# A change to a kernel

A Trainium2 kernel in raw Bass. Each change is traced through the code before it is run; then its result is given, and at the end why.

## The inputs

From the reference program:

~~~python
D_MODEL = 1024
BATCH = 1
SEQ = 512
DEPTH = 2
CHUNK = 64
Q_BLOCK = 128
HEAD_DIM = 64
D_MIX = D_MODEL
A_HEADS = 6
A_LEFT_CHUNKS = 8
A_REL_MAX = 128
A_NUM_REL = CHUNK + A_REL_MAX
B_HEADS = 5
IDX_HEADS = 8
IDX_DIM = 32
TOPK_MAX = 256
C_HEADS = 5
C_Q_RANK = 384
C_KV_RANK = 256
C_NOPE = 64
C_ROPE = 32
C_V = 64
D_FF = 2816
ROPE_THETA = 10000.0
EPS = 1e-6
NEG = -1e30
A_W = A_HEADS * HEAD_DIM
B_W = B_HEADS * HEAD_DIM
C_W = C_HEADS * C_V
IN_SIZES = (A_W, A_W, A_W, B_W, B_W, B_W, IDX_HEADS * IDX_DIM, IDX_DIM, IDX_HEADS,
            C_Q_RANK, C_KV_RANK, C_ROPE)
D_IN = 3 * A_W + 3 * B_W + IDX_HEADS * IDX_DIM + IDX_DIM + IDX_HEADS + C_Q_RANK + C_KV_RANK + C_ROPE
DEPTH_2 = 1
N_MEM = 256
FOX_HEADS = D_MODEL // HEAD_DIM
FOX_W = FOX_HEADS * HEAD_DIM
SB_HEADS = D_MODEL // HEAD_DIM
SB_W = SB_HEADS * HEAD_DIM
LRU_W = D_MODEL
LRU_BLOCKS = D_MODEL // HEAD_DIM
LRU_BW = LRU_W // LRU_BLOCKS
LRU_CONV = 4
LRU_C = 8.0
MEM_HEADS = 4
MEM_W = MEM_HEADS * MEM_HD
def setup_inputs(seed=0):
    out = dict(first_inputs(seed))
    for name, value in second_inputs(seed + 1).items():
        if name != "x":
            out[name + "_2"] = value
    return out
def setup_inputs(seed=0):
    import zlib
    import numpy as np
    out = dict(_drawn_inputs(seed))
    spreads = {}
    factors = {'ffn1_norm': 3.017,
     'mix_norm': 2.918,
     'a_rel_bias': 4.658,
     'c_q_norm': 8.0,
     'c_kv_norm': 8.0,
     'ffn2_norm': 3.848,
     'attn_norm_g_2': 6.161,
     'mem_norm_g_2': 8.0,
     'fox_q_norm_g_2': 8.0,
     'fox_k_norm_g_2': 8.0,
     'lru_conv_b_2': 4.781,
     'lru_b_a_2': 46.94,
     'lru_b_x_2': 40.879,
     'mem_q_norm_g_2': 8.0,
     'mem_k_norm_g_2': 8.0,
     'b_gate_2': 29.943,
     'ffn_norm_g_2': 14.202,
     'ffn_conv_b_2': 40.447}
    for name, (base, spread) in spreads.items():
        noise = np.random.default_rng([zlib.crc32(name.encode()), seed]).standard_normal(out[name].shape)
        drawn = base * np.exp(spread * noise) if base else spread * noise
        out[name] = __import__('jax').numpy.asarray(drawn.astype(out[name].dtype))
    for name, factor in factors.items():
        out[name] = (out[name] * factor).astype(out[name].dtype)
    return out
~~~

## The kernel

This version passes the check below. Parts that the changes do not touch are left out, as marked.

~~~python
from contextlib import ExitStack
import numpy as np
import concourse.bass as bass
from concourse import mybir
F32 = mybir.dt.float32
F32R = mybir.dt.float32r
ACT = mybir.ActivationFunctionType
ALU = mybir.AluOpType
P = 128
S = 512
D = 1024
KT = D // P
TT = S // P
# ... lines 14 to 17 left out
CHUNK = 64
# ... lines 19 to 23 left out
AQ, AK, AV, BQ, BK, BV, IQ, IK, IW, CQ, CKV, CKR = (
# ... lines 25 to 28 left out
(W_FINAL, W_ATTN, W_MEM, W_FFN, W_FQ, W_FK, W_MQ, W_MK, W_CW, W_CB, W_BA, W_BX, W_LAM, W_BG, W_FW, W_FB,
 W_BF) = np.cumsum([0, 8, 8, 8, 8, 1, 1, 2, 2, 32, 8, 8, 8, 8, 32, 66, 22]).tolist()
NV2 = W_BF + 1
C_ID, C_R64, C_R32, C_J, C_TRI, C_NEG1, C_CAUSAL, C_STRICT, NCON = 0, 1, 2, 3, 4, 5, 6, 7, 8
U_GU, U_DN = 2 * FT, FT
# ... lines 34 to 40 stand in the diff
U_WO = U_WOA + 3
U_FFN2 = U_WO + KT
U_LAYER = U_FFN2 + U_FFN
assert U_LAYER % RING == 0
BLOCK2 = LAYERS * U_LAYER
# ... lines 46 to 64 left out
def build(nc, A, out):
# ... lines 66 to 108 left out
    B = [nc.alloc_psum_tensor(f"bank{i}", [P, S], F32) for i in range(8)]
# ... lines 110 to 171 left out
        for _ in norm_act_parts(act, *args):
            pass
    def norm_pe(pe, *args):
        for _ in norm_pe_parts(pe, *args):
            pass
    def norm_dve(dve, *args):
        for _ in norm_dve_parts(dve, *args):
            pass
    def norm_act_parts(act, src, n, width, dim, t0, n0, ready, stat_bank, dst=None):
# ... lines 181 to 186 left out
        act.activation(RS[:, 0, 0:width // P], stat_bank[:, 0:width // P], ACT.Sqrt,
                       bias=EPSC[:, 0:1], scale=1.0 / dim).then_inc(nm_rt, 1)
# ... lines 189 to 212 left out
    def norm_dve_parts(dve, src, n, width, gain, t0, n0, bc_bank, dst=None):
# ... lines 214 to 236 left out
    def norm_pool(pool, n, t0, dst, width=S):
# ... lines 238 to 246 left out
    def normed(e, n0, k):
        e.wait_ge(nm_lo_odd if k % 2 else nm_lo_even, n0 * (KT // 2) + (k // 2 + 1))
# ... lines 249 to 258 left out
    def down_sp(sp, q, c, wd):
        def rows(qq, cc, k):
# ... lines 261 to 310 left out
        def tile(qq, cc, bank, ready=None):
# ... lines 312 to 326 left out
    def down_pe(pe, q, c, f):
        def rows(qq, cc, k, start=False, stop=False, order=range(KT)):
# ... lines 329 to 342 left out
        rows(q, c, 0, start=True, order=[4, 5, 6, 7, 0, 1, 2, 3])
# ... lines 344 to 353 left out
    QA = g("a_q", 0, [P, 3, S])
    KA = g("a_k", 6, [P, 3, S])
    VA = g("a_v", 12, [P, TT, 384])
    QB = g("b_q", 18, [P, 3, S])
    KB_ = g("b_k", 24, [P, 3, S])
    VB = g("b_v", 30, [P, TT, 328])
    IQT = g("index_q", 36, [P, 2, S])
# ... lines 361 to 366 left out
    KC = g("c_k", 70, [P, 5, S])
# ... lines 368 to 370 left out
    CQR = g("c_q_raw", 48, [P, 3, S])
    CKVR = g("c_kv_raw", 58, [P, 2, S])
# ... lines 373 to 383 left out
    VH = g("pair_v_hi", 88, [P, TT, 192], F32R)
    VLO = g("pair_v_lo", 91, [P, TT, 192], F32R)
# ... lines 386 to 395 left out
    WI = sb("index_weights", [P, TT, 8])
    M8 = sb("eight_largest", [P, 8])
    pj_mm = sem("projected")
    pj_ev = sem("projection_read")
    post_mm = sem("post_mm")
    post_done = sem("post_done")
# ... lines 402 to 405 left out
    sc_rl = sem("index_relu")
# ... lines 407 to 429 left out
    def item(unit, kind, dst, M=P, kt=KT, col=0, stride=P, scale=1.0, rows=None, cos=0, units=1, computed=None,
             shared=False, scaled_rows=None):
        computed = computed or (rows.stop if rows else M)
        def columns(w, c, k):
            tile = w[:, slot(c + (k if units == 2 else 0)), :]
            a = k * stride + col
            return tile[:, a:a + computed]
        return dict(unit=unit, kind=kind, dst=dst, M=M, kt=kt, columns=columns, scale=scale, units=units,
                    rows=rows or slice(0, M), cos=cos, computed=computed, shared=shared, scaled_rows=scaled_rows)
    def posts(items):
# ... lines 440 to 461 stand in the diff
              scale=c_scale, rows=slice(64, 96), cos=2) for h in range(5)]
        + [item(2, "copy", KC[0:64, h, :], M=64, kt=2, col=h * P, stride=0, units=2) for h in range(5)]
        + [item(2, "v", VCV[:, :, h * 64:(h + 1) * 64], M=64, kt=2, col=h * P + 64, stride=0, units=2)
           for h in range(5)])
    N_I1, N_I2 = len(first_items), len(first_items) + len(second_items)
    N_P1, N_P2 = len(posts(first_items)), len(posts(first_items)) + len(posts(second_items))
    N_ITEMS, N_POSTS = N_I2 + len(c_items), N_P2 + len(posts(c_items))
    def unit_starts(items, s):
        return s == 0 or items[s]["unit"] != items[s - 1]["unit"]
    def unit_ends(items, s):
        return s == len(items) - 1 or items[s]["unit"] != items[s + 1]["unit"]
    def alone(items, s):
        return unit_starts(items, s) and unit_ends(items, s) and items[s]["units"] == 1
    def banked(items, s):
        return sum(1 for t in range(s + 1) if not alone(items, t) and not items[t]["shared"])
    N_M1, N_M2 = banked(first_items, len(first_items) - 1), banked(second_items, len(second_items) - 1)
    N_MM = N_M1 + N_M2 + banked(c_items, len(c_items) - 1)
    class Banks:
        def __init__(self, proj, post, stat=None):
            self.proj, self.post, self.stat_bank = proj, post, stat
        def acc(self, items, s):
            at = s - 1 if items[s]["shared"] else s
            return B[self.proj[at % len(self.proj)]]
        def acc_free(self, items, s):
            last = s - len(self.proj)
            return last + 1 if 0 <= last and last + 1 < s and items[last + 1]["shared"] else last
        def out(self, r):
            return B[self.post[r % len(self.post)]]
        def stat(self, hn, r, n):
            if self.stat_bank is None:
                return self.out(r)[:, 0:n]
            return B[self.stat_bank][:, (hn % 2) * 64:(hn % 2) * 64 + n]
# ... lines 494 to 499 stand in the diff
    def project_act(*args, **kw):
        for _ in project_act_parts(*args, **kw):
            pass
    def project_dve(*args, **kw):
# ... lines 504 to 510 stand in the diff
            if hook:
                hook(pe, s)
            if s < len(items):
                x = items[s]
                if unit_starts(items, s):
                    split_ready(pe, q, c + x["unit"] + x["units"] - 1)
                if not x["shared"]:
                    pe.wait_ge(pj_ev, p0 + (banks.acc_free(items, s) + 5))
# ... lines 519 to 524 stand in the diff
                                        x["columns"](WH, c + x["unit"], k), x["columns"](WL, c + x["unit"], k),
                                        xh(k, s), xl(k, s), k == 0, k == x["kt"] - 1)
                    last.then_inc(w_used if alone(items, s) else pj_mm, 1)
                    if not alone(items, s) and (unit_ends(items, s) or items[s + 1]["shared"]):
                        pe.drain()
                        pe.sem_inc(w_used, x["units"])
            if thirds and (s >= len(items) or items[s]["shared"]):
                yield
                yield
            if s - 2 >= 0 and s - 2 < len(items) and items[s - 2]["kind"] == "hnorm":
                rr, hn, nc_ = todo[s - 2]
                pe.wait_ge(hn_rr, hn + 1)
                pe.wait_ge(post_done, r0 + (rr + 3 - len(banks.post)))
                for t in range(width // P):
                    src = RR[:, rr % 2, t:t + 1].to_broadcast([P, P]) if nc_ == 1 else TMP[:, t * P:(t + 1) * P]
                    last = pe.transpose(banks.out(rr)[:, t * P:(t + 1) * P], src, c_block(C_ID))
                last.then_inc(post_mm, 1)
            if 1 <= s <= len(items) and items[s - 1]["kind"] not in ("copy", "skip"):
                x = items[s - 1]
                r += 1
                M, rows = x["M"], x["rows"]
                if r == 0 and post_ready:
                    post_ready(pe)
                pe.wait_ge(pj_ev, p0 + (s + 4))
                if x["kind"] == "hnorm":
                    hn = hn0 + x["hn"]
                    todo[s - 1] = (r, hn, x["nc"])
                    stat = banks.stat(x["hn"], r, width // P * x["nc"])
                    if banks.stat_bank is None:
                        pe.wait_ge(post_done, r0 + (r + 3 - len(banks.post)))
# ... lines 555 to 561 left out
                    yield
                    continue
                pe.wait_ge(post_done, r0 + (r + 3 - len(banks.post)))
                pass_wait(pe)
                bank = banks.out(r)
                if x["kind"] == "v":
                    for t in range(width // P):
                        last = pe.transpose(bank[:, t * M:(t + 1) * M], T[rows, r % 2, t * P:(t + 1) * P],
                                            CON[rows, C_ID, rows])
                else:
                    src = T[0:M, r % 2, 0:S] if x["kind"] == "rope" else x["dst"][x["rows"]] \
                        if x["dst"].shape[0] == M else x["dst"]
                    last = pe.matmul(bank[0:M, :], CON[rows, C_R32 if x["cos"] else C_R64, 0:M], src,
# ... lines 575 to 584 stand in the diff
                x = items[s]
                if unit_starts(items, s):
                    hi(act, q, c + x["unit"] + AHEAD)
                M = x["M"]
                src = banks.acc(items, s)[x["rows"] if in_ring(x) else slice(0, M), 0:width]
                if alone(items, s):
                    act.wait_ge(w_used, q * RING + (c + x["unit"] + 5))
                elif not x["shared"]:
                    act.wait_ge(pj_mm, m0 + banked(items, s))
                dst = x["dst"]
                if x["kind"] not in ("copy", "skip"):
                    r += 1
                if in_ring(x):
                    act.wait_ge(post_done, r0 + (r + 1))
                    dst = T[x["rows"], r % 2, 0:width]
                elif dst.shape[0] < M:
                    src = banks.acc(items, s)[x["rows"], 0:width]
                if "free" in x and not in_ring(x):
                    act.wait_ge(*x["free"])
                if "sqb" in x:
                    act.wait_ge(hn_st, hn0 + (x["hn"] + len(x["pair"])))
                    act.activation(dst, src, ACT.Copy, scale=x["scale"])
                    act.activation(SG[:, x["sqb"], 0:width], src, ACT.Square).then_inc(pj_ev, 1)
                else:
                    act.activation(dst, src, ACT.Copy, scale=x["scale"]).then_inc(pj_ev, 1)
                if unit_ends(items, s) and x["units"] == 2:
                    hi(act, q, c + x["unit"] + 1 + AHEAD)
            if 1 <= s <= len(items) and items[s - 1]["kind"] == "hnorm":
                x = items[s - 1]
                n = width // P * x["nc"]
                act.wait_ge(hn_st, hn0 + x["hn"] + 3)
                rr = r_of(items, s - 1)
                act.activation(RS[:, rr % 2, 0:n], banks.stat(x["hn"], rr, n), ACT.Sqrt,
                               bias=EPSC[:, 0:1], scale=1.0 / x["dim"]).then_inc(hn_rt, 1)
            yield
    def r_of(items, s):
        return sum(1 for y in items[:s] if y["kind"] not in ("copy", "skip"))
    def second_unit(dve, q, c, items, s):
        if unit_ends(items, s) and items[s]["units"] == 2:
            lo(dve, q, c + items[s]["unit"] + 1 + AHEAD)
    def project_dve_parts(dve, q, c, items, p0, r0, width=S, hn0=0, hook=None, banks=ALONE):
        dve.drain()
        for s in range(len(items) + 2):
            if hook:
                hook(dve, s - 1)
            if s < len(items) and unit_starts(items, s):
                lo(dve, q, c + items[s]["unit"] + AHEAD)
            if s >= 2 and items[s - 2]["kind"] == "hnorm":
                x = items[s - 2]
                r = r_of(items, s - 2)
                dve.wait_ge(post_mm, r0 + (r + 1))
                for dst in x["pair"]:
                    last = dve.scalar_tensor_tensor(dst[0], dst[0], dst[1], banks.out(r)[:, 0:width], ALU.mult,
                                                    ALU.mult)
                last.then_inc(post_done, 1)
            if 1 <= s <= len(items) and items[s - 1]["kind"] not in ("copy", "skip"):
                x = items[s - 1]
                M, rows = x["M"], x["rows"]
                r = r_of(items, s - 1)
                if x["kind"] == "hnorm":
                    n = width // P * x["nc"]
                    dve.wait_ge(hn_rt, hn0 + x["hn"] + 1)
# ... lines 647 to 652 left out
                    yield
                    continue
                dve.wait_ge(post_mm, r0 + (r + 1))
                bank = banks.out(r)
                if x["kind"] == "v":
                    if "free" in x:
                        dve.wait_ge(*x["free"])
                    dve.tensor_copy(x["dst"], bank[:, 0:width // P * M].rearrange("p (t m) -> p t m", m=M)
                                    ).then_inc(post_done, 1)
                    if s < len(items):
                        second_unit(dve, q, c, items, s)
                    yield
                    continue
                src = T[0:M, r % 2, 0:S] if x["kind"] == "rope" else x["dst"][rows] \
                    if x["dst"].shape[0] == M else x["dst"]
                dst = x["dst"] if x["kind"] == "rope" else src
                dve.tensor_tensor(TMP[rows, :], bank[rows, :], ROPE[rows, x["cos"] + 1, :], ALU.mult)
                dve.tensor_tensor(dst, src, ROPE[rows, x["cos"], :], ALU.mult)
                dve.drain()
                last = dve.tensor_tensor(dst, dst, TMP[rows, :], ALU.add)
                if x["scaled_rows"]:
                    dve.drain()
                    last = dve.tensor_scalar(dst[x["scaled_rows"]], dst[x["scaled_rows"]], 0.125, None, ALU.mult)
                last.then_inc(post_done, 1)
# ... lines 677 to 679 left out
            yield
    def woven(n_a, n_b, a, b):
        for i in range(n_a):
            for _ in range((i + 1) * n_b // n_a - i * n_b // n_a):
                next(b, None)
            next(a, None)
        for _ in a:
            pass
        for _ in b:
            pass
    def mix_sp(sp, l, q, w_in, w_uq, w_ukv, w_out):
        for t in range(N_MIX):
            load_cols(sp, q, U_MIX + t, w_in, t * P)
# ... lines 693 to 697 left out
        sp.wait_ge(hv_done, l * HEADS + 7)
        pass_wait(sp)
        sp.dma_start(x_flat, dram_x).then_inc(x_back, 16)
        for k in range(3):
            load(sp, q, U_WOA + k, RAW[:, slot(U_WOA + k), :], w_out[k * P:(k + 1) * P, :])
        for m in range(KT):
            load(sp, q, U_WO + m, raw_tile(U_WO + m, 5, P),
# ... lines 705 to 737 stand in the diff
                dve.tensor_scalar(score, relu, WI[:, i, 0:1], None, ALU.mult).then_inc(sc_acc, 1)
            else:
                dve.scalar_tensor_tensor(score, relu, WI[:, i, h:h + 1], score, ALU.mult, ALU.add
                                         ).then_inc(sc_acc, 1)
            dve.drain()
    def select_rounds(dve):
        for i in range(1, TT):
# ... lines 745 to 748 left out
            for _ in range(P // 8):
# ... lines 750 to 753 left out
                yield
            dve.tensor_scalar(score, score, TAKEN / 1.5, NEG, ALU.is_gt, ALU.mult)
            dve.drain()
    def step(i, width, qk, mask, v, out, group, kts=None):
        return dict(i=i, width=width, qk=qk, mask=mask, v=v, out=out, group=group, kts=width // P)
    def head_steps(q, k, half, mask, group, bank, extra=None):
        steps = []
        for i in range(TT):
            w = (i + 1) * P
            cols = slice(i * P, w)
# ... lines 764 to 769 left out
    def v_halves(tile, at=slice(0, 3, 2)):
# ... lines 771 to 773 left out
    def half_rows(half):
        return slice(64 * half, 64 * half + 64)
    a_steps, a_jobs = [], []
    for g_ in range(3):
        for half in range(2):
            rows = half_rows(half)
            a_steps += head_steps((QH[rows, g_ % 2, :], QAL[rows, g_, :]), (KH[rows, g_ % 2, :], KAL[rows, g_, :]),
                                  half, lambda i, w, half=half: BM[:, half, S - w:S], g_, 3)
        a_jobs += [[(QA[:, g_, :], QH[:, g_ % 2, :], QAL[:, g_, :])], [(KA[:, g_, :], KH[:, g_ % 2, :], KAL[:, g_, :])],
                   v_job(VA[:, :, g_ * P:(g_ + 1) * P])]
# ... lines 784 to 790 left out
    def b_head(h, half, place_, slot_, group):
        rows = half_rows(h % 2)
        q, k = QH2[slot_][rows, place_, :], KH2[slot_][rows, place_, :]
        return head_steps((q, QBL[rows, h // 2, :]), (k, KBL[rows, h // 2, :]), half, selected_mask, group, 4)
# ... lines 795 to 812 left out
    N_STEPS = len(a_steps) + len(cb_steps)
    HEADS, JOBS = N_STEPS // TT, len(a_jobs) + len(cb_jobs)
# ... lines 815 to 820 left out
        def __init__(self, scores, turned, n_turned, probs, parts=None, late=False):
# ... lines 822 to 831 left out
    WITH_PROJECTIONS = Places(lambda n, w: B[n % 2][:, 0:w], lambda m, a, b: B[2 + 2 * (m % 2)][:, a:b], 2,
                              lambda m, w: (GU[:, 0, 0:w], GU[:, 1, 0:w], PROB2[:, 0:w], PROB3[:, 0:w])[m % 4], PT_X)
    IN_CB = Places(lambda n, w: B[n % 2][:, 0:w], lambda m, a, b: B[(2, 3, 6)[m % 3]][:, a:b], 3,
                   lambda m, w: (SG[:, 0, 0:w], SG[:, 1, 0:w], TMP[:, 0:w], T[:, 0, 0:w])[m % 4], PT_CB, late=True)
    def split_act(act, jobs, j, s0, waits=()):
        for w in waits:
            act.wait_ge(*w)
        for raw, hi_, lo_ in jobs[j]:
            last = act.activation(hi_, raw, ACT.Copy)
        last.then_inc(sp_hi, 1)
    def split_pool(pool, jobs, j, s0):
        pool.wait_ge(sp_hi, s0 + (j + 1))
        for raw, hi_, lo_ in jobs[j]:
            last = pool.tensor_tensor(lo_, raw, hi_.bitcast(F32), ALU.subtract)
        last.then_inc(sp_lo, 1)
    def attend_pe(*args, **kw):
        for _ in attend_pe_parts(*args, **kw):
            pass
    def attend_act(*args, **kw):
        for _ in attend_act_parts(*args, **kw):
            pass
    def attend_dve(*args, **kw):
        for _ in attend_dve_parts(*args, **kw):
# ... lines 855 to 861 left out
    def attend_pe_parts(pe, steps, n0, l0, h0, s0, y0, at, hook=None, banks=2):
        for n in range(len(steps) + at.rounds):
# ... lines 864 to 877 left out
            if n >= at.used and (n - at.used) % TT == 0 and n - at.used < len(steps):
                h = (n - at.used) // TT
                x = steps[h * TT]
                if h % 2 == 0:
                    pe.wait_ge(sp_lo, s0 + (3 * (h // 2) + 3))
                    pe.wait_ge(y_lo, y0 + (h // 2 + 3 - banks))
                pe.wait_ge(pl_done, l0 + (TT * h + TT + 2))
# ... lines 885 to 902 left out
    def attend_act_parts(act, steps, n0, h0, s0, y_of, jobs, waits, at, hook=None):
        act.drain()
        pairs = len(jobs) // 3
        for n in range(len(steps) + at.rounds):
            if hook:
                hook(act, n)
            if n < len(steps):
                w = steps[n]["width"]
                act.wait_ge(smax_done, n0 + (n + 3))
                p = at.probs(n, w)
                act.activation(p, p, ACT.Exp, bias=MX[:, n % 4:n % 4 + 1], scale=-1.0,
                               accum_out=SUM[:, n % 4:n % 4 + 1]).then_inc(exp_done, 1)
            for m in turned_at(n - at.copied, len(steps), at.late):
                w = steps[m]["width"]
                act.wait_ge(tr_done, n0 + (m + 3))
                if m % TT == 0:
                    act.wait_ge(hv_done, h0 + (m // TT + 1))
                act.activation(at.block(0, steps[m]), at.turned(m, 0, w).rearrange("p (k c) -> p k c", c=P), ACT.Copy
                               ).then_inc(pt_done, 1)
            pair = pair_taken(n - TT - at.used, len(steps))
            if pair is not None:
                act.wait_ge(hv_done, h0 + (2 * pair + 3))
                for bank, dst_hi, dst_lo in y_of(steps[8 * pair]["group"]):
                    act.activation(dst_hi, B[bank][:, :], ACT.Copy).then_inc(y_hi, 1)
            if n < len(steps):
                pair = n // 8
                if n % 8 == 5:
                    if pair > 0:
                        split_act(act, jobs, 3 * pair + 2, s0, waits(3 * pair + 2) + [(hv_done, h0 + (2 * pair + 1))])
                    if pair + 1 < pairs:
                        used = [(qk_done, n0 + 8 * (pair - 1) + 8)] if pair else []
                        split_act(act, jobs, 3 * (pair + 1), s0, waits(3 * (pair + 1)) + used)
                if n % 8 == 6 and pair + 1 < pairs:
                    split_act(act, jobs, 3 * (pair + 1) + 1, s0, waits(3 * (pair + 1) + 1))
            yield
    def attend_dve_parts(dve, steps, n0, y0, y_of, at, hook=None):
        dve.drain()
        for n in range(len(steps) + at.rounds):
# ... lines 941 to 945 left out
            if n < len(steps):
# ... lines 947 to 953 left out
                dve.tensor_tensor_reduce(out=at.probs(n, w), in0=at.scores(n, w), in1=x["mask"],
                                         scale=-1.0, scalar=3.0e38, op0=ALU.add, op1=ALU.min,
# ... lines 956 to 1030 left out
    def mem_dve_parts(dve, steps, n0, y0, y_of, per_group, at):
        dve.drain()
        for n in range(len(steps) + LAG + 3):
            if n < len(steps):
# ... lines 1035 to 1039 left out
                dve.tensor_tensor_reduce(out=at.probs(n, w), in0=at.scores(n, w), in1=x["mask"],
                                         scale=-1.0, scalar=3.0e38, op0=ALU.add, op1=ALU.min,
# ... lines 1042 to 1062 left out
    def layer_y(group):
# ... lines 1064 to 1066 left out
    def bias_dma(pool, l, h):
        if h >= 2:
            pool.wait_ge(smax_done, l * N_STEPS + (TT * (h - 1) + 2))
            pass_wait(pool)
        pool.dma_start(BM[:, h % 2, :], A["bias"][bass.ds(l * 6 + h, 1)].rearrange("a p s -> (a p) s")
                       ).then_inc(bm_in[h % 2], 16)
# ... lines 1073 to 1077 left out
    def a_output_pe(pe, l, q, m):
# ... lines 1079 to 1082 left out
        for k in range(3):
            yh, yl = y_tile(k)
            last = products(pe, B[(5, 7)[m % 2]][:, :], U_WOA + k, slice(m * P, (m + 1) * P), yh, yl, k == 0, k == 2)
# ... lines 1086 to 1097 left out
    def out_pe(pe, q, c, x0, ready, tiles):
        for m in range(KT):
            split_ready(pe, q, c + m)
            if m >= 4:
                pe.wait_ge(x_done, x0 + (m - 3))
            for k, (xh, xl) in enumerate(tiles):
                if m == 0:
                    ready(pe, k)
                last = products(pe, B[m % 4][:, :], c + m, slice(k * P, (k + 1) * P), xh, xl, k == 0,
# ... lines 1107 to 1115 left out
    N_T, N_N = 8 + 8 + 3 + 2 + 8, 5
    XL = 3 * KT
    N_A = len(a_steps)
    def cq_tile(k):
        return CQR[:, k, :]
    def ckv_tile(k):
# ... lines 1122 to 1137 stand in the diff
            next(norms[n], None)
    dram_x = nc.dram_tensor("parked_x", (P, KT * S), F32, kind="Internal").ap()
    x_flat = X[:, :, :].rearrange("p k s -> p (k s)")
    def matrix(l, n):
# ... lines 1142 to 1147 left out
    def layer_act(act, l):
        q = l * QL
        norm_act(act, x_tile, KT, S, D, l * N_T, l * N_N, lambda e, k: e.wait_ge(x_done, l * XL + (k + 1)), B[0],
                 h_parts())
        ffn_act(act, q, 0, l * 2)
        norm_act(act, x_tile, KT, S, D, l * N_T + 8, l * N_N + 1,
                 lambda e, k: e.wait_ge(x_done, l * XL + (KT + k + 1)), B[0], h_parts())
        def relu_used(e, k):
            if k == 0:
                e.wait_ge(sc_acc, l * N_SC + (N_SC + 2))
        no_wait = lambda e, k: None
# ... lines 1159 to 1181 stand in the diff
                j = C_SPLITS[s]
                e.wait_ge(kr_done, l * 4 + 4)
                split_act(e, cb_jobs, j, l * JOBS + len(a_jobs), [(post_done, l * N_POSTS + (N_P2 + (3, 3, 8)[j] + 2))])
        project_act(act, q, U_UQ, c_items, l * N_ITEMS + N_I2, l * N_POSTS + N_P2, m0=l * N_MM + N_M1 + N_M2,
                    hook=c_hook)
# ... lines 1187 to 1190 left out
        attend_act(act, cb_steps, l * N_STEPS + N_A, l * HEADS + 6, l * JOBS + len(a_jobs), layer_y, cb_jobs,
                   lambda j: [(post_done, l * N_POSTS + (N_POSTS + 2)), (k4_in, l * 16 + 16)], IN_CB, hook=out_hook)
        for m in range(KT):
            hi(act, q, U_WO + m + AHEAD)
        norm_act(act, x_tile, KT, S, D, l * N_T + 21, l * N_N + 4,
                 lambda e, k: e.wait_ge(x_done, l * XL + (2 * KT + k + 1)), B[4], h_parts())
        ffn_act(act, q, U_FFN2, l * 2 + 1)
    def layer_dve(dve, l):
        q = l * QL
        dve.tensor_copy(VC[:, :], VL[:, bass.ds(l, 1), :].rearrange("p a c -> p (a c)"))
        norm_dve(dve, x_tile, KT, S, lambda k: VC[:, V_FFN1 + k:V_FFN1 + k + 1], l * N_T, l * N_N, B[1], h_parts())
        ffn_dve(dve, q, 0, l * 2)
        x_update_dve(dve, l * 2, 0.5)
        norm_dve(dve, x_tile, KT, S, lambda k: VC[:, V_MIX + k:V_MIX + k + 1], l * N_T + 8, l * N_N + 1, B[1], h_parts())
        dve.wait_ge(rope_in, l * 16 + 16)
        pass_wait(dve)
        rounds = select_rounds(dve)
        norms = (norm_dve_parts(dve, cq_tile, 3, S, lambda k: VC[:, V_CQ + k:V_CQ + k + 1], l * N_T + 16,
# ... lines 1209 to 1224 stand in the diff
        woven(A_ROUNDS, len(second_items) + 2,
              attend_dve_parts(dve, a_steps, l * N_STEPS, l * 8, layer_y, WITH_PROJECTIONS, hook=hook),
              project_dve_parts(dve, q, U_MIX + N_FIRST, second_items, l * N_ITEMS + N_I1, l * N_POSTS + N_P1,
# ... lines 1228 to 1239 stand in the diff
        out_dve(dve, q, U_WO)
        norm_dve(dve, x_tile, KT, S, lambda k: VC[:, V_FFN2 + k:V_FFN2 + k + 1], l * N_T + 21, l * N_N + 4, B[5], h_parts())
        ffn_dve(dve, q, U_FFN2, l * 2 + 1)
        x_update_dve(dve, l * 2 + 1, 0.5)
        dve.drain()
    def layer_pool(pool, l):
# ... lines 1246 to 1249 left out
        pool.dma_start(ROPE[:, :, :], A["rope"].rearrange("p (a s) -> p a s", s=S)).then_inc(rope_in, 16)
        bias_dma(pool, l, 0)
        bias_dma(pool, l, 1)
# ... lines 1253 to 1256 left out
        pool.wait_ge(post_done, l * N_POSTS + 3)
# ... lines 1258 to 1260 left out
        for j in range(3):
            split_pool(pool, a_jobs, j, l * JOBS)
        bias_dma(pool, l, 2)
        split_pool(pool, a_jobs, 3, l * JOBS)
# ... lines 1265 to 1278 stand in the diff
        pool.wait_ge(smax_done, l * N_STEPS + (N_A + 2))
        pass_wait(pool)
        pool.drain()
        for h in range(1, 5):
            pool.tensor_copy(KC[64:96, h, :], KC[64:96, 0, :]).then_inc(kr_done, 1)
        pool.drain()
        for j in range(len(cb_jobs)):
            split_pool(pool, cb_jobs, j, l * JOBS + len(a_jobs))
        norm_pool(pool, KT, l * N_T + 21, h_parts())
        ffn_pool(pool, l * 2 + 1)
    def layer_pe(pe, l):
        q = l * QL
        hh, hl = h_parts()
        norm_pe(pe, KT, S, l * N_T, l * N_N, B[0], B[1])
        ffn_pe(pe, q, 0, l * 2, lambda e, k: normed(e, l * N_N, k))
        norm_pe(pe, KT, S, l * N_T + 8, l * N_N + 1, B[0], B[1])
        def index_ready(e):
            e.wait_ge(ik_in, l * 48 + 48)
            e.wait_ge(post_done, l * N_POSTS + (4 + 2))
        norms = (norm_pe_parts(pe, 3, S, l * N_T + 16, l * N_N + 2, B[7], B[7]),
# ... lines 1299 to 1318 stand in the diff
        for k in range(2):
            normed(pe, l * N_N + 3, k)
        project_pe(pe, q, U_UQ, c_items, l * N_ITEMS + N_I2, l * N_POSTS + N_P2,
                   lambda k, s: (cq_parts if s < 5 else ckv_parts)[0](k),
                   lambda k, s: (cq_parts if s < 5 else ckv_parts)[1](k))
        pe.wait_ge(post_done, l * N_POSTS + (N_POSTS + 2))
        def out_hook(e, n):
            if n % TT == 2 and n // TT < KT:
                a_output_pe(e, l, q, n // TT)
        attend_pe(pe, cb_steps, l * N_STEPS + N_A, l * N_STEPS + N_A, l * HEADS + 6, l * JOBS + len(a_jobs), l * 8 + 3,
                  IN_CB, hook=out_hook, banks=1)
        out_pe(pe, q, U_WO, l * XL + 2 * KT, lambda e, k: e.wait_ge(y_lo, l * 8 + (8 + 2)),
               [y_tile(k) for k in range(3, 8)])
        norm_pe(pe, KT, S, l * N_T + 21, l * N_N + 4, B[4], B[5])
        ffn_pe(pe, q, U_FFN2, l * 2 + 1, lambda e, k: normed(e, l * N_N + 4, k))
# ... lines 1334 to 1349 left out
    FXV = g("pair_v", 80, [P, 4, TT, P])
# ... lines 1351 to 1421 left out
    def fox_pair_items(pair, unit, hn, free=None):
# ... lines 1423 to 1459 left out
    for g_ in range(8):
        for half in range(2):
            rows, h_ = half_rows(half), 2 * g_ + half
# ... lines 1463 to 1527 left out
    def branch_pe(pe, c, b, ready):
        hh, hl = h_parts()
# ... lines 1530 to 1555 left out
    def sb_pe(pe, first):
        for n in range(len(sb_seq) + 6):
            if n < len(sb_seq):
# ... lines 1559 to 1561 left out
                if n % 8 == 0:
                    p = n // 8
                    pe.wait_ge(post_done, RS1 + (p - 1 if p >= 2 else 0) + 2)
                    pe.wait_ge(pj_ev, PS1 + (3 * (p - 1) if p >= 2 else 0) + 4)
# ... lines 1566 to 1754 left out
    def lru_pe(pe, c):
        hh, hl = h_parts()
# ... lines 1757 to 1812 left out
    def up2_pe(pe, c, f, h_ready):
        hh, hl = h_parts()
        def tile(i, cc, bank, ready=None):
# ... lines 1816 to 1861 left out
    def block2_act(act):
# ... lines 1863 to 1873 left out
        act.activation(f, f, ACT.Exp, scale=-1.0)
# ... lines 1875 to 1899 left out
        act.activation(LT[:, 0, :], LT[:, 1, :], ACT.Exp, scale=-1.0).then_inc(lam_e, 1)
# ... lines 1901 to 1989 left out
    def block2_pe(pe):
        hh, hl = h_parts()
# ... lines 1992 to 2008 left out
        pe.wait_ge(post_done, RF + 2)
# ... lines 2010 to 2021 left out
        woven(SB_WOVEN, 3 * (len(sb_items1) + 2), sb_pe(pe, lambda e: e.wait_ge(mx_done, 2 * KT + 2)),
# ... lines 2023 to 2026 left out
        out_pe(pe, 0, C0 + U_OUT2, X0, lambda e, k: e.wait_ge(ml_done, k + 2), [(hh(k), hl(k)) for k in range(KT)])
# ... lines 2028 to 2031 left out
    def _(sp):
# ... lines 2033 to 2040 left out
    def _(act):
# ... lines 2042 to 2056 left out
    def _(dve):
# ... lines 2058 to 2077 left out
    def _(pool):
# ... lines 2079 to 2087 left out
    def _(pe):
# ... lines 2089 to 2096 left out
def constants():
# ... lines 2098 to 2112 left out
    def rope(d):
        inv = np.float32(10000.0) ** (-np.arange(0, d, 2, dtype=np.float32) / np.float32(d))
        ang = np.arange(S, dtype=np.float32)[None, :] * inv[np.arange(P) % (d // 2)][:, None]
        return [np.cos(ang), np.sin(ang)]
    return (np.ascontiguousarray(con.reshape(P, -1), dtype=np.float32),
            np.ascontiguousarray(np.stack(rope(64) + rope(32), 1).reshape(P, -1), dtype=np.float32))
def lay_out(inputs):
# ... lines 2120 to 2135 left out
         columns(a["ffn_conv_w_2"][0].reshape(-1)), columns(a["ffn_conv_b_2"][0]), bf], 1)
    rel = np.clip(S - 1 - np.arange(5 * P), -(CHUNK - 1), P) + (CHUNK - 1)
    skew = np.arange(S)[None, :] + (P - 1 - np.arange(P))[:, None]
    arrays["bias"] = a["a_rel_bias"][:, :, rel][:, :, skew].reshape(LAYERS * 6, P, S)
# ... lines 2140 to 2146 stand in the diff
    arrays["con"], arrays["rope"] = constants()
    for n in ("ffn1_w_gate", "ffn1_w_up", "ffn1_w_down", "c_w_uq", "c_w_ukv", "w_out", "ffn2_w_gate",
              "ffn2_w_up", "ffn2_w_down"):
        arrays[n] = a[n]
    for n in ("w_in_2", "lru_w_a_2", "lru_w_x_2", "w_mem_kv_2", "w_branch_2", "w_out_2", "w_up_2", "w_down_2"):
# ... lines 2152 to 2164 left out
~~~

## The check

Each version is built for the chip and then run in the instruction-level simulator with its race detector on. The run must end, and the outputs must be finite and agree with the reference within bounds. A version can fail by a data race, a semaphore race, a deadlock, NaN or inf, wrong values, a read of memory that it has not written, or a refusal by the build. The simulator fills memory that was never written with NaN and refuses most reads of bytes that still belong to an earlier tile. The race detector takes semaphore waits and drains, with what follows from them, as order. Queue order serves between TensorE's matmuls and transposes, except in the row-tile case below; on another engine it does not order a compute instruction's write after an earlier compute instruction's read, whatever the distance. It also counts as data races, when nothing orders them, two engines on one PSUM bank and 32-partition quadrant, reads included; two matmuls from different row tiles of one tiling mode into one bank and quadrant; and two Pool instructions in which different Q7 cores both read or both write the same 16 partitions, the cores being counted from each operand's start partition. A wait on an engine's compute instruction covers its earlier compute instructions. Most reads of SBUF or PSUM bytes last written under another tensor's name are refused, padding included.

## Change 1, to the kernel above

~~~diff
--- before.py
+++ after.py
@@ -34,7 +34,7 @@
 U_FFN = U_GU + U_DN
 U_MIX = U_FFN
 N_MIX = 25
-N_FIRST = 12
+N_FIRST = 6
 U_UQ = U_MIX + N_MIX
 U_UKV = U_UQ + 2
 U_WOA = U_UKV + 2
@@ -440,22 +440,24 @@
         return [x for x in items if x["kind"] != "copy"]
     def in_ring(x):
         return x["kind"] in ("rope", "v")
+    def a_group(g_, unit):
+        return [item(unit, "copy", QA[:, g_, :], scale=CHUNK ** -0.5), item(unit + 1, "copy", KA[:, g_, :]),
+                item(unit + 2, "v", VA[:, :, g_ * P:(g_ + 1) * P])]
     first_items = (
         [item(0, "rope", IKT[0:32, :], M=32, cos=2, computed=40),
          item(0, "v", VB[:, :, 320:328], M=8, rows=slice(32, 40), shared=True)]
         + [item(1 + t, "rope", IQT[:, t, :], scale=32 ** -0.5, cos=2) for t in range(2)]
-        + [item(3 + t, "copy", QA[:, t, :], scale=CHUNK ** -0.5) for t in range(3)]
-        + [item(6 + t, "copy", KA[:, t, :]) for t in range(3)]
-        + [item(9 + t, "v", VA[:, :, t * P:(t + 1) * P]) for t in range(3)])
+        + a_group(0, 3))
     second_items = (
-        [item(t, "copy", CQR[:, t, :]) for t in range(3)]
-        + [item(3 + t, "copy", CKVR[:, t, :]) for t in range(2)]
-        + [item(5 + t, "rope", QB[:, t, :], scale=0.125) for t in range(2)]
-        + [item(7 + t, "rope", KB_[:, t, :]) for t in range(2)]
-        + [item(9, "rope", QB[:, 2, :], scaled_rows=slice(0, 64))]
-        + [item(10 + t, "v", VB[:, :, t * P:(t + 1) * P]) for t in range(2)]
-        + [item(12, "v", VB[:, :, 256:320], M=64, computed=96),
-           item(12, "rope_in_place", KC[64:96, 0, :], M=96, rows=slice(64, 96), cos=2, shared=True)])
+        a_group(1, 0) + a_group(2, 3)
+        + [item(6 + t, "copy", CQR[:, t, :]) for t in range(3)]
+        + [item(9 + t, "copy", CKVR[:, t, :]) for t in range(2)]
+        + [item(11 + t, "rope", QB[:, t, :], scale=0.125) for t in range(2)]
+        + [item(13 + t, "rope", KB_[:, t, :]) for t in range(2)]
+        + [item(15, "rope", QB[:, 2, :], scaled_rows=slice(0, 64))]
+        + [item(16 + t, "v", VB[:, :, t * P:(t + 1) * P]) for t in range(2)]
+        + [item(18, "v", VB[:, :, 256:320], M=64, computed=96),
+           item(18, "rope_in_place", KC[64:96, 0, :], M=96, rows=slice(64, 96), cos=2, shared=True)])
     c_scale = 96 ** -0.5
     c_items = (
         [item(h // 3, "rope_in_place", QC[0:96, h, :], M=96, kt=3, col=(h % 3) * 96, stride=288 if h < 3 else 192,
@@ -494,6 +496,7 @@
     ALONE = Banks((0, 1, 2, 3), (4, 5), 6)
     WOVEN = Banks((5,), (6, 7))
     WOVEN_SB = Banks((5,), (6,))
+    FIRST = Banks((0, 1, 2, 3), (4, 6))
     def project_pe(*args, **kw):
         for _ in project_pe_parts(*args, **kw):
             pass
@@ -504,7 +507,7 @@
         for _ in project_dve_parts(*args, **kw):
             pass
     def project_pe_parts(pe, q, c, items, p0, r0, xh, xl, ready=None, width=S, hn0=0, post_ready=None, hook=None,
-                         banks=ALONE, thirds=False):
+                         banks=ALONE, thirds=False, third_hook=None):
         r = -1
         todo = {}
         for s in range(len(items) + 2):
@@ -519,6 +522,8 @@
                     for k in range(x["kt"]):
                         if thirds and k in (3, 6):
                             yield
+                        if third_hook and k % 3 == 0:
+                            third_hook(pe, 3 * s + k // 3)
                         if ready and s == 0:
                             ready(pe, k)
                         last = product3(pe, banks.acc(items, s)[0:x["computed"], 0:width],
@@ -575,10 +580,15 @@
                                      start=True, stop=True)
                 last.then_inc(post_mm, 1)
             yield
-    def project_act_parts(act, q, c, items, p0, r0, width=S, hn0=0, hook=None, m0=0, banks=ALONE):
+    def project_act_parts(act, q, c, items, p0, r0, width=S, hn0=0, hook=None, m0=0, banks=ALONE, third_hook=None):
         act.drain()
         r = -1
         for s in range(len(items) + (2 if hook else 1)):
+            if third_hook:
+                for t in range(3):
+                    third_hook(act, 3 * s + t)
+                    if t < 2:
+                        yield
             if hook:
                 hook(act, s)
             if s < len(items):
@@ -705,33 +715,32 @@
                  w_out[3 * P:8 * P, m * P:(m + 1) * P].rearrange("(k p) c -> p k c", p=P))
     score_steps = [(i, h) for i in range(1, TT) for h in range(8)]
     N_SC = len(score_steps)
-    SC_FROM, SC_EACH = 5, 3
+    SC_EACH = 3
     def relu_tile(x):
         return CSC[x // 2 % 2][:, :] if x % 2 else SG[:, x // 2 % 2, :]
-    def scores_at(s):
-        first = SC_EACH * (s - SC_FROM)
-        return [(x, *score_steps[x]) for x in range(first, first + SC_EACH) if 0 <= x < N_SC]
-    def score_pe(pe, x0, s, ready):
-        if s == SC_FROM:
+    def score_pe(pe, x0, x, ready):
+        if x == 0:
             ready(pe)
-        for x, i, h in scores_at(s):
+        if x < N_SC:
+            i, h = score_steps[x]
             rows = slice(32 * (h % 4), 32 * (h % 4) + 32)
-            pe.wait_ge(sc_rl, x0 + (x + 1))
-            pe.matmul(B[6 + x % 2][:, 0:(i + 1) * P], IQT[rows, h // 4, i * P:(i + 1) * P],
+            pe.wait_ge(sc_rl, x0 + (x + 2))
+            pe.matmul(B[7][:, 0:(i + 1) * P], IQT[rows, h // 4, i * P:(i + 1) * P],
                       IKT[rows, 0:(i + 1) * P], start=True, stop=True).then_inc(sc_mm, 1)
-    def score_act(act, x0, s):
-        for x, i, h in scores_at(s):
+    def score_act(act, x0, x):
+        if x < N_SC:
+            i, h = score_steps[x]
             act.wait_ge(sc_mm, x0 + (x + 1))
             if x >= 4:
                 act.wait_ge(sc_acc, x0 + (x - 1))
-            act.activation(relu_tile(x)[:, 0:(i + 1) * P], B[6 + x % 2][:, 0:(i + 1) * P], ACT.Relu
-                           ).then_inc(sc_rl, 1)
+            act.activation(relu_tile(x)[:, 0:(i + 1) * P], B[7][:, 0:(i + 1) * P], ACT.Relu).then_inc(sc_rl, 1)
     def score_dve(dve, x0, s):
-        if s == SC_FROM:
+        if s == 0:
             dve.drain()
             dve.tensor_scalar(WI[:, :, :], VB[:, :, 320:328], 8 ** -0.5, None, ALU.mult)
             dve.drain()
-        for x, i, h in scores_at(s):
+        for x in range(SC_EACH * s, min(SC_EACH * (s + 1), N_SC)):
+            i, h = score_steps[x]
             score, relu = SEL[:, i, 0:(i + 1) * P], relu_tile(x)[:, 0:(i + 1) * P]
             dve.wait_ge(sc_rl, x0 + (x + 3))
             if h == 0:
@@ -1122,16 +1131,23 @@
         return CKVR[:, k, :]
     cq_parts = (lambda k: CQH[:, k, :]), (lambda k: CQL[:, k, :])
     ckv_parts = (lambda k: CKH[:, k, :]), (lambda k: CKL[:, k, :])
-    NORMS_ACT = {4: (0,), 6: (0,), 8: (0, 1), 10: (1,), 12: (1,)}
-    NORMS_PE = NORMS_DVE = {5: (0,), 7: (0,), 9: (1,), 11: (1,)}
-    A_SPLITS = {13: (0, 1), 14: (2,)}
+    NORMS_ACT = {10: (0,), 12: (0,), 14: (0, 1), 16: (1,), 18: (1,)}
+    NORMS_PE = NORMS_DVE = {11: (0,), 13: (0,), 15: (1,), 17: (1,)}
+    A_SPLITS = {7: (0, 1), 8: (2,)}
     C_SPLITS = {8: 0, 12: 1, 15: 2}
-    N_AV = r_of(first_items, 10) + 1
+    def a_job_waits(l):
+        def waits(j):
+            g_, part = divmod(j, 3)
+            if part < 2:
+                return [(pj_ev, l * N_ITEMS + (N_I1 + 3 * (g_ - 1) + part + 1 + 4))]
+            return [(post_done, l * N_POSTS + (N_P1 + g_ + 2))]
+        return waits
     IN_FIRST = Banks((5,), (6,))
     def next_round(rounds, n):
         for _ in range(n):
             next(rounds, None)
     A_ROUNDS = len(a_steps) + 2
+    B_FROM, N_ROUNDS = 5 * TT, (TT - 1) * (P // 8) + 1
     OUT_SPLITS = {16: 0, 38: 1}
     def next_parts(norms, at, s):
         for n in at.get(s, ()):
@@ -1159,23 +1175,23 @@
         norms = (norm_act_parts(act, cq_tile, 3, S, 384, l * N_T + 16, l * N_N + 2, relu_used, B[7], cq_parts),
                  norm_act_parts(act, ckv_tile, 2, S, 256, l * N_T + 19, l * N_N + 3, no_wait, B[7], ckv_parts))
         def first_hook(e, s):
-            score_act(e, l * N_SC, s)
             if s in A_SPLITS:
                 e.drain()
                 for j in A_SPLITS[s]:
-                    split_act(e, a_jobs, j, l * JOBS, [(post_done, l * N_POSTS + (N_AV + 2))])
-        project_act(act, q, U_MIX, first_items, l * N_ITEMS, l * N_POSTS, m0=l * N_MM, hook=first_hook)
+                    split_act(e, a_jobs, j, l * JOBS, [(post_done, l * N_POSTS + (N_P1 + 2))] if j == 2 else [])
+        project_act(act, q, U_MIX, first_items, l * N_ITEMS, l * N_POSTS, m0=l * N_MM, hook=first_hook, banks=FIRST)
         def second_hook(e, s):
-            if s in (4, 8):
+            if s in (10, 14):
                 e.drain()
             next_parts(norms, NORMS_ACT, s)
         act.wait_ge(x_parked, l * 16 + 16)
         pass_wait(act)
-        woven(A_ROUNDS, len(second_items) + 2,
-              attend_act_parts(act, a_steps, l * N_STEPS, l * HEADS, l * JOBS, layer_y, a_jobs,
-                               lambda j: [(post_done, l * N_POSTS + (N_P1 + 2))], WITH_PROJECTIONS),
+        woven(A_ROUNDS, 3 * (len(second_items) + 2),
+              attend_act_parts(act, a_steps, l * N_STEPS, l * HEADS, l * JOBS, layer_y, a_jobs, a_job_waits(l),
+                               WITH_PROJECTIONS),
               project_act_parts(act, q, U_MIX + N_FIRST, second_items, l * N_ITEMS + N_I1, l * N_POSTS + N_P1,
-                                m0=l * N_MM + N_M1, hook=second_hook, banks=IN_FIRST))
+                                m0=l * N_MM + N_M1, hook=second_hook, banks=IN_FIRST,
+                                third_hook=lambda e, x: score_act(e, l * N_SC, x)))
         def c_hook(e, s):
             if s in C_SPLITS:
                 e.drain()
@@ -1209,16 +1225,14 @@
                                 l * N_N + 2, B[7], cq_parts),
                  norm_dve_parts(dve, ckv_tile, 2, S, lambda k: VC[:, V_CKV + k:V_CKV + k + 1], l * N_T + 19,
                                 l * N_N + 3, B[7], ckv_parts))
-        def first_hook(e, s):
-            score_dve(e, l * N_SC, s)
-            next_round(rounds, 1 if 8 <= s <= 12 else 0)
-        project_dve(dve, q, U_MIX, first_items, l * N_ITEMS, l * N_POSTS, hook=first_hook)
+        project_dve(dve, q, U_MIX, first_items, l * N_ITEMS, l * N_POSTS, banks=FIRST)
         bias_dve(dve, l, 0)
         def hook(e, n):
             if n % TT == 3 and n // TT + 1 < 6:
                 bias_dve(e, l, n // TT + 1)
-            next_round(rounds, 1 + n % 2)
+            next_round(rounds, 1 if n >= 4 else 0)
         def second_hook(e, s):
+            score_dve(e, l * N_SC, s + 1)
             next_parts(norms, NORMS_DVE, s)
         dve.wait_ge(x_parked, l * 16 + 16)
         pass_wait(dve)
@@ -1228,12 +1242,11 @@
                                 hook=second_hook, banks=IN_FIRST))
         project_dve(dve, q, U_UQ, c_items, l * N_ITEMS + N_I2, l * N_POSTS + N_P2,
                     hook=lambda e, s: next_round(rounds, 1))
-        for _ in rounds:
-            pass
         lo(dve, q, U_WOA + 2)
         def out_hook(e, n):
             if n in OUT_SPLITS:
                 lo(e, q, U_WO + OUT_SPLITS[n])
+            next_round(rounds, 1 if n < B_FROM - 1 else N_ROUNDS if n == B_FROM - 1 else 0)
             if n % TT == 3 and n // TT < KT:
                 a_output_dve(e, l, n // TT)
         attend_dve(dve, cb_steps, l * N_STEPS + N_A, l * 8 + 3, layer_y, IN_CB, hook=out_hook)
@@ -1265,14 +1278,13 @@
         split_pool(pool, a_jobs, 4, l * JOBS)
         bias_dma(pool, l, 3)
         bias_dma(pool, l, 4)
-        split_pool(pool, a_jobs, 5, l * JOBS)
-        split_pool(pool, a_jobs, 6, l * JOBS)
+        for j in range(5, 8):
+            split_pool(pool, a_jobs, j, l * JOBS)
+        bias_dma(pool, l, 5)
         norm_pool(pool, 3, l * N_T + 16, cq_parts)
-        split_pool(pool, a_jobs, 7, l * JOBS)
-        bias_dma(pool, l, 5)
         norm_pool(pool, 2, l * N_T + 19, ckv_parts)
         split_pool(pool, a_jobs, 8, l * JOBS)
-        pool.wait_ge(post_done, l * N_POSTS + (N_P1 + 5 + 2))
+        pool.wait_ge(post_done, l * N_POSTS + (N_P1 + 7 + 2))
         pass_wait(pool)
         pool.dma_start(KB_[0:64, 2, :], QB[64:128, 2, :]).then_inc(k4_in, 16)
         pool.wait_ge(post_done, l * N_POSTS + (N_P2 + 2))
@@ -1299,20 +1311,21 @@
                  norm_pe_parts(pe, 2, S, l * N_T + 19, l * N_N + 3, B[7], B[7]))
         project_pe(pe, q, U_MIX, first_items, l * N_ITEMS, l * N_POSTS,
                    lambda k, s: hh(k), lambda k, s: hl(k),
-                   ready=lambda e, k: normed(e, l * N_N + 1, k),
-                   hook=lambda e, s: score_pe(e, l * N_SC, s, index_ready))
-        pe.wait_ge(pj_ev, l * N_ITEMS + (N_I1 + 4))
-        pe.wait_ge(post_done, l * N_POSTS + (N_P1 + 2))
-        pe.wait_ge(sc_rl, l * N_SC + (N_SC + 2))
+                   ready=lambda e, k: normed(e, l * N_N + 1, k), banks=FIRST)
+        def first_scores(e, n):
+            if n == 0:
+                e.wait_ge(pj_ev, l * N_ITEMS + (N_I1 + 4))
+                e.wait_ge(post_done, l * N_POSTS + (N_P1 + 2))
         def second_hook(e, s):
-            if s == 9:
+            if s == 15:
                 e.wait_ge(nm_hf, l * N_T + 19)
             next_parts(norms, NORMS_PE, s)
         woven(A_ROUNDS, 3 * (len(second_items) + 2),
               attend_pe_parts(pe, a_steps, l * N_STEPS, l * N_STEPS, l * HEADS, l * JOBS, l * 8, WITH_PROJECTIONS,
-                              banks=1),
+                              hook=first_scores, banks=1),
               project_pe_parts(pe, q, U_MIX + N_FIRST, second_items, l * N_ITEMS + N_I1, l * N_POSTS + N_P1,
-                               lambda k, s: hh(k), lambda k, s: hl(k), hook=second_hook, banks=IN_FIRST, thirds=True))
+                               lambda k, s: hh(k), lambda k, s: hl(k), hook=second_hook, banks=IN_FIRST, thirds=True,
+                               third_hook=lambda e, x: score_pe(e, l * N_SC, x, index_ready)))
         pe.wait_ge(pj_ev, l * N_ITEMS + (N_I2 + 4))
         pe.wait_ge(post_done, l * N_POSTS + (N_P2 + 2))
         pe.wait_ge(y_lo, l * 8 + (3 + 2))
@@ -2140,7 +2153,11 @@
     w = a["w_in"]
     def blank(n):
         return np.zeros((LAYERS, D, n), np.float32)
-    parts = [w[:, :, IK:IK + 40], blank(88), w[:, :, IQ:IQ + 256], w[:, :, AQ:AQ + 1152], w[:, :, CQ:CQ + 640],
+    parts = [w[:, :, IK:IK + 40], blank(88),
+             w[:, :, IQ:IQ + 256]]
+    for g_ in range(3):
+        parts += [w[:, :, c:c + P] for c in (AQ + g_ * P, AK + g_ * P, AV + g_ * P)]
+    parts += [w[:, :, CQ:CQ + 640],
              w[:, :, BQ:BQ + 256], w[:, :, BK:BK + 256], w[:, :, BQ + 256:BQ + 320], w[:, :, BK + 256:BK + 320],
              w[:, :, BV:BV + 320], w[:, :, CKR:CKR + 32], blank(32)]
     arrays["w_mix"] = np.concatenate(parts, 2)
~~~

### Trace

1. Hunks, in the diff's order.
- `N_FIRST` 12 to 6.
- `a_group` adds QA, KA, VA items; first list is 7 items, second 20.
- `FIRST = Banks((0, 1, 2, 3), (4, 6))`.
- `third_hook` in `project_pe_parts` and `project_act_parts`; the latter gains two yields a step.
- `score_pe/act` go per score x, all on B[7], `score_dve` still per step s, with sc_mm, sc_rl, sc_acc, SG, CSC, SEL, WI.
- `NORMS_*`, `A_SPLITS` shift; `a_job_waits` on pj_ev and post_done; `B_FROM`, `N_ROUNDS`.
- Act, DVE, Pool and PE layer code: scores move into the A attention, selection may run on into cb attention.
- `lay_out`: columns of w_mix reordered.

2. Units and columns. The first list takes units 0, 1, 2, 3, 4, 5 (six). The second takes 0 to 18 (19). 6 + 19 = 25 = `N_MIX`. In `lay_out`: IK 40 + 88 blank is one unit, IQ two, then q, k, v of group 0, 1, 2, then CQ 640 = five units, matching `6 + t` and `9 + t`; BQ at 11, BK at 13, the mixed tile at 15, BV from 16, last half tile with CKR at 18. All agree.

3. Posts. First list: IKT, VB tail, IQT twice, VA0, so N_P1 = 5. `index_ready` waits post_done for 4 + 2, the four index posts with the offset of 2. Second: VA1, VA2, QB0, QB1, KB0, KB1, QB2 are seven; Pool waits `N_P1 + 7 + 2` before copying QB to KB_. That count is right.

4. Banks while the first list runs. Accumulators are 0 to 3, posts 4 and 6. The second list's first product goes to B[5] and its first score to B[7], before `first_scores` at attention round 0. Does anything still hold 5 or 7? FIRST uses neither. The product waits pj_ev at p0 + 4, all earlier items. `first_scores` then waits all seven evacuations and five posts before B[0] and B[4] are reused. The first post into B[6] waits post_done at r0 + 2, every earlier post. Clean.

5. Score semaphores on one bank. sc_rl starts at 2, as `score_dve` waits x + 3 for relu x. PE waits x + 2: x = 0 passes at once, x = 1 needs relu 0, x = 23 needs relu 22. So B[7] never has PE and ScalarE together, and the different row tiles `32 * (h % 4)` are separated by that wait too. The open B[5] accumulation is in another bank, so start flags do not clear it: the Trainium skill's PSUM page limits that clearing to one bank.

6. Relu tiles: four of them. At x >= 4 Act waits sc_acc at x - 1, which with the offset of 2 is x - 3 accumulations, covering x - 4, the former user. SG is not in WITH_PROJECTIONS, whose probabilities use GU, PROB2, PROB3. The placement of CSC is left out; its bytes cannot be checked against QH, KH or PROB.

7. Part counts. PE yields at k = 3, at k = 6 and at the end: three per item, and two extra yields for the shared item and the two trailing steps. 3 × 22 = 66. Act gives t = 0, t = 1, then the third part with hook and evacuation: also 66. DVE gives 22. A_ROUNDS = 26. Score x sits in part x on both PE and Act.

8. Can the weave deadlock on scores? DVE step s wants relu 3s + 2, in Act part 3s + 2. Before round i DVE has run floor(22(i+1)/26) steps and Act floor(66(i+1)/26) parts, at least three times as many, so Act reaches it before round i. Backward: Act part 3s + 1 needs accumulation 3s - 3, in DVE step s - 1, which precedes DVE round i' no later than Act's. Trips: Act part 4 needs x = 0, DVE step 0; Act part 23 needs x = 19, DVE step 6. PE part x needs relu x - 1, an earlier Act part. The post of item s - 1 is in PE part 3s + 2, again within DVE's share. No cycle.

9. Act waiting on its own pj_ev. At n = 5, job 3 needs second item 0: 15 parts have run, steps 0 to 4 complete. At n = 6 job 4 needs item 1; at n = 13 job 6 needs item 3, at n = 14 job 7 needs item 4, all long issued. Value: N_I1 + 3(g - 1) + part + 1 + 4 is exactly the item's own increment over the offset of 4. Jobs 5 and 8 wait for posts N_P1 + 1 and N_P1 + 2 plus the offset. `waits` is never called with j < 3, as pair + 1 >= 1 and the call with 3 * pair + 2 stands under `if pair > 0`.

10. Initial splits: QA0 and KA0 are evacuated at s = 4 and 5; `A_SPLITS` acts at 7 after `e.drain()`. VA0 posts at DVE step 7; job 2 at 8 waits N_P1 + 2. The loop runs to s = 8 because a hook is given. Good.

11. Pool order. Split 7 comes from Act n = 14; bias 5 waits 16 maxima, DVE n = 15, and is read at n = 19. Then both norms stand before split 8. Can PE wait for split 8 while the ckv norm waits for PE? Job 8's high half is issued at Act n = 21, so PE's wait for nine sp_lo comes after its scores of 21. The last ckv Act part is at s = 18, part 56, before Act round 22; it needs DVE's norm part in step 18, before DVE round 22, and PE's at s = 17, part 51, before PE round 20. Act round 21 already needs PE's score and turn work for that round, so no new PE work is demanded. The value of `at.used` is left out, but the printed waits show no cycle.

12. Norm inputs. CQR items 6 to 8 are evacuated before the drain at 10; CKVR 9 and 10 before that at 14. The norm's B[7] and scratch: `relu_used` waits all 24 accumulations, and scores end at s = 7, so B[7] is free by s = 11. PE's `nm_hf` wait moved to 15, after Act s = 14. The shift is uniform.

13. Selection. At n = 4 DVE has run four steps, x up to 11; rows i = 1 need x <= 7. The 16 rounds of i = 1 last n = 4 to 19; by n = 20 all scores are done, covering i = 2 and 3. `score_dve` drains after each accumulation. WI is formed at step 0 (`s + 1` with s = -1), after the opening drain and VB's tail post. Is SEL finished before its mask use? Three times 16 resumes plus one is N_ROUNDS = 49, spent at cb round 19 at the latest, and the generator ends on a drain. `5 * TT` = 20 fits five C heads first; the order of cb_steps is left out. The new overlap is on one engine, and the selection's visible operands are SEL and M8.

14. Weighing: operands are legal (PE to PSUM, ScalarE and VectorE reads, no Pool access to PSUM). The riskiest access is the single-bank score on B[7] during attention, closed by `pe.wait_ge(sc_rl, x0 + (x + 2))`. The remaining doubt is hidden overlays such as CSC, which now stays live beside the A split tiles. Forecast: it passes.

Verdict before the run: it passes the check (chance of passing: 73 in 100).

### Result

The version passed the check. It also gave the right result on a Trainium2 chip.

## Why change 1 passed

A near version deadlocked:

~~~text
DeadlockException: Deadlock detected!
simulate(): machine quiescent with 9 timeline(s) still parked — deadlock:
  Core 0: ACT waits for DVE, DVE waits for ACT.
  The program has branches, so an instruction said to be still to come may never run.
  Core 0: ACT is stuck at I-2190 (Activation, kernel.py:193): norm_scaled (Sem123) is 16 and must be >= 17. DVE I-5118 (TensorScalarPtr, kernel.py:230) adds 1 on each pass of its loop, and DVE is stuck in that loop at I-5900; 60 more instructions would add to it.
[cut]
~~~

From that version to this one:

~~~diff
--- before.py
+++ after.py
@@ -585,6 +585,4 @@
         r = -1
         for s in range(len(items) + (2 if hook else 1)):
-            if hook:
-                hook(act, s)
             if third_hook:
                 for t in range(3):
@@ -592,4 +590,6 @@
                     if t < 2:
                         yield
+            if hook:
+                hook(act, s)
             if s < len(items):
                 x = items[s]
~~~

The break that the near version shows is the place of the norm hook inside an Act step. Act and DVE each alternate attention rounds with projection parts, and each queue stalls at a wait. With 26 rounds, Act part 3s + 2 and DVE step s fall before the same round: 66(i+1)/26 >= 3s + 3 is the same condition as 22(i+1)/26 >= s + 1. In the passing version `hook(act, s)` follows the loop over `third_hook`, so it runs in part 3s + 2. DVE's `hook(dve, s - 1)` runs the norm part listed for s - 1 in step s.

The near version ran the Act hook in part 3s. The message has Act waiting for `norm_scaled` to reach 17 while it is 16, the count of the two earlier eight-tile norms, so the first `cq_tile` was unscaled.

Likely this is the norm part at s = 14: part 42 falls before Act round 16, part 44 before round 17, and DVE step 14 before round 17. Act therefore waited ahead of round 16 for DVE work behind DVE's round 16, and DVE waited for Act. DVE's exact wait is left out. The rule comes from the code and the message.

The trace in hindsight. The forecast was right. Step 11 came nearest: it placed the last ckv Act part, "part 56", and DVE's step 18 before the same round 22, which recounts correctly. It did this for one norm part only, and step 12 covered the rest with "The shift is uniform". Step 14 named B[7] as the riskiest access, not the hook position. Steps 6, 11 and 13 left open CSC's placement, `at.used` and the order of `cb_steps`; the pass settles these for the simulator, and the chip run gave the right result.

To carry over. When a hook with cross-engine waits is put into a step split into several woven parts, compute which part it runs in and check, for every such hook, that the producer's part falls before the same or an earlier round on its own queue.
